# A change to a kernel

A Trainium2 kernel in raw Bass. Each change is traced through the code before it is run; then its result is given, and at the end why.

## The inputs

From the reference program:

~~~python
D_MODEL = 1024
BATCH = 1
SEQ = 1024
DEPTH = 1
DEC_BATCH = 8
DEC_SEQ = 1
PAST_LEN = 8192
PAGE_SIZE = 128
D_ATTN = D_MODEL // 2
D_CONV = D_MODEL // 2
N_HEADS = 8
HEAD_DIM = D_ATTN // N_HEADS
N_KV_HEADS = N_HEADS
N_IDX_HEADS = 8
IDX_DIM = 64
TOPK_MAX = 256
CONV_W = 31
N_BUCKETS = 32
MAX_DISTANCE = 128
Q_BLOCK = 128
EPS = 1e-6
D_IN_PROJ = 2 * D_ATTN + 2 * N_KV_HEADS * HEAD_DIM + N_IDX_HEADS * IDX_DIM + IDX_DIM + N_IDX_HEADS + 3 * D_CONV
kernel_name = "hymba_dsa_conformer_decode_step"
_drawn_inputs = setup_inputs
def setup_inputs(seed: int = 0) -> dict:
    key = jax.random.key(seed)
    ks = jax.random.split(key, 20)
    n_pages = PAST_LEN // PAGE_SIZE
    n_phys = (DEC_BATCH * n_pages * 5) // 4
    nrm = jax.random.normal
    f32 = jnp.float32
    x_prompt = nrm(ks[0], (BATCH, SEQ, D_MODEL), f32)
    x_sample = nrm(ks[1], (DEC_BATCH, DEC_SEQ, D_MODEL), f32)
    cache_k = nrm(ks[2], (DEPTH, n_phys, PAGE_SIZE, N_KV_HEADS, HEAD_DIM), f32)
    cache_v = nrm(ks[3], (DEPTH, n_phys, PAGE_SIZE, N_KV_HEADS, HEAD_DIM), f32)
    cache_k_idx = nrm(ks[4], (DEPTH, n_phys, PAGE_SIZE, IDX_DIM), f32)
    state_conv = 0.5 * nrm(ks[5], (DEPTH, DEC_BATCH, CONV_W - 1, D_CONV), f32)
    page_table = jax.random.permutation(ks[6], n_phys)[:DEC_BATCH * n_pages].reshape(DEC_BATCH, n_pages).astype(jnp.int32)
    rel_bias = 0.5 * nrm(ks[7], (N_BUCKETS, N_HEADS), f32)
    norm_g = 1.0 + 0.05 * nrm(ks[8], (DEPTH, D_MODEL), f32)
    w_in = nrm(ks[9], (DEPTH, D_MODEL, D_IN_PROJ), f32) * (D_MODEL ** -0.5)
    q_norm_g = 1.0 + 0.05 * nrm(ks[10], (DEPTH, HEAD_DIM), f32)
    k_norm_g = 1.0 + 0.05 * nrm(ks[11], (DEPTH, HEAD_DIM), f32)
    dw_w = nrm(ks[12], (DEPTH, CONV_W, D_CONV), f32) * (CONV_W ** -0.5)
    dw_b = 0.02 * nrm(ks[13], (DEPTH, D_CONV), f32)
    ln_g = 1.0 + 0.05 * nrm(ks[14], (DEPTH, D_CONV), f32)
    ln_b = 0.02 * nrm(ks[15], (DEPTH, D_CONV), f32)
    w_out = nrm(ks[16], (DEPTH, D_ATTN + D_CONV, D_MODEL), f32) * ((D_ATTN + D_CONV) ** -0.5)
    return {'x_prompt': x_prompt, 'x_sample': x_sample, 'cache_k': cache_k, 'cache_v': cache_v,
            'cache_k_idx': cache_k_idx, 'state_conv': state_conv, 'page_table': page_table,
            'rel_bias': rel_bias, 'norm_g': norm_g, 'w_in': w_in, 'q_norm_g': q_norm_g,
            'k_norm_g': k_norm_g, 'dw_w': dw_w, 'dw_b': dw_b, 'ln_g': ln_g, 'ln_b': ln_b,
            'w_out': w_out}
def setup_inputs(seed=0):
    import zlib
    import numpy as np
    out = dict(_drawn_inputs(seed))
    spreads = {}
    factors = {'rel_bias': 3.054, 'q_norm_g': 8.0, 'dw_b': 5.588, 'ln_g': 3.714, 'ln_b': 8.0}
    for name, (base, spread) in spreads.items():
        noise = np.random.default_rng([zlib.crc32(name.encode()), seed]).standard_normal(out[name].shape)
        drawn = base * np.exp(spread * noise) if base else spread * noise
        out[name] = jnp.asarray(drawn.astype(out[name].dtype))
    for name, factor in factors.items():
        out[name] = (out[name] * factor).astype(out[name].dtype)
    return out
~~~

## The kernel

This version passes the check below. Parts that the changes do not touch are left out, as marked.

~~~python
import concourse.bass as bass
from concourse import mybir
F32 = mybir.dt.float32
BF16 = mybir.dt.bfloat16
U16 = mybir.dt.uint16
U32 = mybir.dt.uint32
I32 = mybir.dt.int32
ALU = mybir.AluOpType
ACT = mybir.ActivationFunctionType
AXX = mybir.AxisListType.X
P = 128
D = 1024
KC = D // P
SEQ = 1024
NT = SEQ // P
NB = 8
ROWS = SEQ + NB
H = 8
HD = 64
DA = H * HD
TOPK = 256
PAST = 8192
PAGE = 128
# ... lines 24 to 26 left out
CW = 31
# ... lines 28 to 30 left out
EPS = 1e-6
BAND = 2 * P
# ... lines 33 to 39 stand in the diff
    import numpy as np
    n = np.arange(0, PAST + 1)
# ... lines 42 to 91 left out
class PsumPlan:
    def __init__(self, nc, units):
        self.units = units
        self.fs = {u: nc.alloc_semaphore(f"psum_full_{u}") for u in units}
        self.ds = {u: nc.alloc_semaphore(f"psum_drained_{u}") for u in units}
# ... lines 97 to 99 left out
        before = [(self.ds[u], self.n[u]) for u in self.units if self.n[u] and self.units[u] & self.units[unit]]
# ... lines 101 to 103 left out
    def full(self, tag):
        u, n = self.at[tag]
        return self.fs[u], n
    def drained(self, tag):
        u, n = self.at[tag]
        return self.ds[u], n
    def fill_sem(self, tag):
        return self.fs[self.at[tag][0]]
    def drain_sem(self, tag):
        return self.ds[self.at[tag][0]]
def build(nc, offs, x_prompt, x_sample, cache_k, cache_v, cache_ki, state_conv, page_table, rel_bias, norm_g,
# ... lines 115 to 117 left out
    scd = nc.dram_tensor("decode_scores", [NB * PAST], F32, kind="Internal").ap()
    tpd = nc.dram_tensor("bias_rows", [H, P * FW], F32, kind="Internal").ap()
# ... lines 120 to 129 left out
    def sb(name, shape, dt, off=None):
        return nc.alloc_sbuf_tensor_at(name, shape, dt, offset=region(nbytes(shape, dt)) if off is None else off)
# ... lines 132 to 134 left out
    rV = region(NT * 512 * 4)
    rQI = region(4 * SEQ * 4)
    rGC = region(4 * SEQ * 4)
# ... lines 138 to 140 left out
    rTP = region(H * BAND * 4)
    rKV = region(8256)
# ... lines 143 to 147 left out
    sgj = sb("sgj", [P, 4, SEQ], BF16, rQK)
    qT = sb("qT", [P, 4, SEQ], F32, rQK)
    meq = sb("meq", [P, SEQ], BF16, rQK + 13408)
    lnsq = sb("lnsq", [P, 4, SEQ], F32, rQK)[:, :, 0:512]
# ... lines 152 to 158 stand in the diff
    drelu = sb("drelu", [P, 2, 512], F32, rGC + 8192)
    Qb = sb("Qb", [P, 4, 2, 4, 8], F32, rGC + 12288)
    Wb = sb("Wb", [P, 4, 4, 4], F32, rGC + 13312)
    wrep = sb("wrep", [NB, 16, 8], F32, rGC + 13568)
    rows34 = sb("rows34", [CW + 3, 512], F32, rGC + 14080)
    kiS = sb("kiS", [NB, HD], F32, rGC + 16128)
    ctmp = sb("ctmp", [P, 2, SEQ], F32, rGC)
    gcT = sb("gcT", [P, 4, SEQ], F32, rGC)
    zsr = sb("zsr", [NB, 4, 512], F32, rGC)
    mk = sb("mk", [P, 2, 512], F32, rGC + 8192)
    stN = sb("stN", [120, 2, 512], F32, rGC + 8192)
# ... lines 170 to 176 stand in the diff
    oneh = sb("oneh", [NBK, FW], F32, rSC)
    selnew = sb("selnew", [NB, P], F32, rSC + 1536)
    SC = sb("SC", [P, 4480], F32, rSC)
    kiT = sb("kiT", [P, SEQ], F32, rKI)
# ... lines 181 to 188 stand in the diff
    srow = sb("srow", [NB, 512], F32, rKV + 6176)
    KVr = sb("KVr", [P, 3, 512], F32, rKV)
# ... lines 191 to 207 left out
    def sk(name, shape, dt):
        o = kat[0]
        kat[0] += (nbytes(shape, dt) + 31) // 32 * 32
# ... lines 211 to 217 stand in the diff
    mcum = sb("mcum", [P, SEQ], U16, rQZ)
    rSD = region((SEG + 1) * 4)
# ... lines 220 to 226 left out
    ident = const("ident")
# ... lines 228 to 236 left out
    wI = sb("wI", [P, NT, 8], F32)
    sT = sb("sT", [P, 4, 4, NB], F32)
    sx = sb("sx", [P, 4, NB], F32)
# ... lines 240 to 259 left out
    dsc = sb("dsc", [P, 8], F32)
    ix = sk("ix", [P, 8, 16], F32)
# ... lines 262 to 277 left out
    def sc(i):
        a = sum((j + 1) * P for j in range(2, i))
        return SC[:, a:a + (i + 1) * P]
    ps = nc.alloc_psum_tensor("ps", [P, 8, 512], F32)
# ... lines 282 to 284 left out
    plan = PsumPlan(nc, units)
    bank = {u: min(b) for u, b in units.items()}
    def pt(tag):
        return ps[:, bank[plan.at[tag][0]], :]
    def pair_of(tag, n):
        b = bank[plan.at[tag][0]]
        return ps[:, b:b + 2, :].rearrange("p b n -> p (b n)")[:, 0:n]
    sem = nc.alloc_semaphore
# ... lines 293 to 309 left out
    ul_out = sem("ul_out")
    tp_out = sem("tp_out")
    tp_in = sem("tp_in")
# ... lines 313 to 316 left out
    ct_used = sem("ct_used")
    cleared = sem("cleared")
    qb_ready = sem("qb_ready")
    wb_ready = sem("wb_ready")
    snew_ready = sem("snew_ready")
# ... lines 322 to 328 stand in the diff
    cand_ready = sem("cand_ready")
    act_counted = sem("act_counted")
# ... lines 331 to 346 stand in the diff
    exp_done = sem("exp_done")
    pv_done = sem("pv_done")
# ... lines 349 to 359 left out
    THIRD = ROWS // 3
    PIECES = 12
    QI_PIECES = [2, 5, 8, 11, 0, 1, 3, 4, 6, 7, 9, 10]
    def piece_rows(m):
        a = m % 3 * THIRD
# ... lines 365 to 371 stand in the diff
    DVE_BLOCKS = (5, 3)
    NA = len(ACT_BLOCKS)
    DVE_CHUNKS = [0, 1, 2, 3]
    NTAP = len(DVE_CHUNKS) * CW
    K_FROM = 2
    AT = {"state": 16, "conv": 19, "mean": 21, "squares": 22, "variance": 25, "spread": 25, "silu": 26, "gate": 28,
          "own_flag": 28, "own_logit": 32, "logits": 33, "rows": 34, "exp": 36, "probs": 37, "columns": 38, "own_prob": 39,
          "own_value": 40, "mix": 57}
    V_AT = [42, 46, 50, 54]
    Y = [(t, half) for t in list(range(NT - 1, 0, -1)) + [NT, 0] for half in range(2)]
# ... lines 382 to 391 stand in the diff
    block.__enter__()
    @block.tensor
    def _(pe):
        seen = {}
        def wait(s, v):
            if seen.get(s.name, 0) < v:
                seen[s.name] = v
                pe.wait_ge(s, v)
        def begin(tag, unit):
            for s, v in plan.take(tag, unit):
                wait(s, v)
            return pt(tag)
        def mm(out, lhsT, rhs, start=True, stop=True):
            return nc.tensor.matmul(out, lhsT, rhs, start=start, stop=stop)
        def tr(out, in_, n=P):
            return nc.tensor.transpose(out, in_, ident[0:n, 0:n])
        wait(const_in, 16)
        for t in range(NT):
            wait(x_normed, t + 1)
            for half in range(2):
# ... lines 412 to 414 left out
                last.then_inc(plan.fill_sem(("xt", t, half)), 1)
# ... lines 416 to 419 left out
        last.then_inc(plan.fill_sem(("xt", NT, 0)), 1)
# ... lines 421 to 424 left out
        last.then_inc(plan.fill_sem("chw"), 1)
        ring = [0]
        def natural(g, t):
# ... lines 428 to 433 left out
            o = begin(("z", g, t), f"b{ring[0] % 4}")
            ring[0] += 1
# ... lines 436 to 446 stand in the diff
            last.then_inc(plan.fill_sem(("zt", g, m)), 1)
        def back_to_rows(g):
            for m in range(2, PIECES, 3):
                wait(*plan.drained(("zt", g, m)))
            o = begin(("z", g, NT), f"b{ring[0] % 4}")
            ring[0] += 1
            for c in range(4):
                last = tr(o[0:NB, c * P:(c + 1) * P], sx[:, c, :])
            last.then_inc(plan.fill_sem(("z", g, NT)), 1)
        def ki_transpose(t):
            wait(*plan.drained(("z", "kw", t)))
            o = begin(("kt", t), f"b{4 + t % 2}")
            tr(o[:, 0:P], kiN[:, t, :, :].rearrange("p a d -> p (a d)")).then_inc(plan.fill_sem(("kt", t)), 1)
        for t in range(NT + 1):
            natural("kw", t)
# ... lines 462 to 464 left out
        wait(small_in, 16 * 6)
# ... lines 466 to 481 stand in the diff
            for pb in range(4):
                for db in range(2):
                    for h in range(H):
                        a = (db * 8 + h) * 4
                        last = mm(o[32 * pb:32 * pb + 32, a:a + 4], srow[:, h * HD + db * 32:h * HD + db * 32 + 32],
                                  const("selpb", NB)[:, pb * 4:pb * 4 + 4])
            last.then_inc(plan.fill_sem("Qb"), 1)
            wait(wb_ready, 1)
            o = begin("Wb", "b5")
            mm(o[:, 0:16], wrep[:].rearrange("b a h -> b (a h)"), const("selpb", NB)).then_inc(plan.fill_sem("Wb"), 1)
        def own_score():
# ... lines 493 to 514 stand in the diff
            o = begin(("dw", n), "b7")
# ... lines 516 to 522 stand in the diff
                src = ct[:, ch % 4].rearrange("p (j d c) -> p d j c", d=2, c=32)
# ... lines 524 to 549 stand in the diff
            transposed("ga", m)
        for m in range(PIECES):
            transposed("gc", m)
        def equal_before():
            wait(made["equals_counted"], 1)
            o = begin("eqoff", "b6")
            mm(o[:, 0:1], const("strict"), dC[:, SEG:SEG + 1]).then_inc(plan.fill_sem("eqoff"), 1)
        def chosen_before():
            wait(made["chosen_counted"], 1)
            o = begin("off", "b7")
            mm(o[:, 0:1], const("strict"), dC[:, SEG:SEG + 1]).then_inc(plan.fill_sem("off"), 1)
        def rank_row(s):
            wait(made["rank_selectors"], 1)
# ... lines 563 to 565 left out
            mm(o[:, :], OH[r:r + 32, b % 2, tl * P:(tl + 1) * P], dM[r:r + 32, 0:SEG]).then_inc(plan.fill_sem(("gr", s)), 1)
        def rank_pages(q):
# ... lines 568 to 572 left out
            last.then_inc(plan.fill_sem(("pages", q)), 1)
        def norm_transpose(n):
# ... lines 575 to 581 left out
            last.then_inc(plan.fill_sem(("tr", g, t)), 1)
# ... lines 583 to 632 left out
        def scores(p):
# ... lines 634 to 638 left out
            L = (i + 1) * P
# ... lines 640 to 655 left out
            last.then_inc(plan.fill_sem(("pt", n, grp)), 1)
# ... lines 657 to 787 left out
    def _(act):
        def copy(out, in_, tag, scale=1.0, func=ACT.Copy):
            act.wait_ge(*plan.full(tag))
            nc.scalar.activation(out, in_, func, scale=scale).then_inc(plan.drain_sem(tag), 1)
# ... lines 792 to 795 left out
        for t in range(NT + 1):
            act.wait_ge(x_in[t], 16)
            src = xn[:, t, :] if t < NT else xs[:, :]
# ... lines 799 to 810 left out
        for t in range(NT + 1):
            tag = ("z", "kw", t)
            act.wait_ge(*plan.full(tag))
            if t < NT:
                nc.scalar.activation(kiN[:, t], pt(tag)[:, 0:HD].unsqueeze(1).broadcast_to([P, 2, HD]), ACT.Copy)
                nc.scalar.activation(wI[:, t, :], pt(tag)[:, HD:HD + 8], ACT.Copy, scale=8 ** -0.5).then_inc(plan.drain_sem(tag), 1)
            else:
                nc.scalar.activation(kiS[:, :], pt(tag)[0:NB, 0:HD], ACT.Copy)
                nc.scalar.activation(wS[:, :], pt(tag)[0:NB, HD:HD + 8], ACT.Copy, scale=8 ** -0.5).then_inc(plan.drain_sem(tag), 1)
# ... lines 820 to 823 left out
        def sample_row(g, func):
            j = ROW_GROUPS.index(g)
            if j == 1:
                act.wait_ge(snew_ready, 1)
            tag = ("z", g, NT)
            act.wait_ge(*plan.full(tag))
            nc.scalar.activation(srow[:, :], pt(tag)[0:NB, :], func).then_inc(plan.drain_sem(tag), 1)
            act.wait_ge(*plan.drained(tag))
            nc.scalar.activation(ss[0:NB, 15:16], ss[0:NB, 14:15], ACT.Copy).then_inc(srow_done, 1)
        def piece_out(g, m, dst, sdst, func):
            a, n = piece_rows(m)
            tag = ("zt", g, m)
            if n < THIRD:
# ... lines 837 to 860 stand in the diff
                act.wait_ge(scd_out[n // 2 % 2], 64 * (n // 4))
            nc.scalar.activation(sc16[n // 2 % 2][:, :, n % 2, :], pt(("dw", n))[0:16, :].rearrange("p (j c) -> p c j", c=32),
# ... lines 863 to 868 stand in the diff
            act.wait_ge(drelu_done, n + 1)
            nc.scalar.activation(ss[0:NB, 15:16], ss[0:NB, 14:15], ACT.Copy).then_inc(plan.drain_sem(("ds", n)), 1)
            if n >= 1:
# ... lines 872 to 906 stand in the diff
                else:
                    copy(V[:, m, :], pt(("z", g, m)), ("z", g, m))
            if g == "ga":
                a, n = piece_rows(m)
                piece_out(g, m, gaT[:, m // 3, a:a + n], sT[:, 2], ACT.Silu)
            if g == "gc":
# ... lines 913 to 918 stand in the diff
                s = sc(i)
# ... lines 920 to 928 left out
        def norm_out(n):
            g, t = NORMED[n]
            if t < NT:
                dst = kT if g == "k" else qT
                if n == NT + 1:
                    act.wait_ge(made["key_bias"], 1)
# ... lines 935 to 937 left out
                copy(dst[:, :, t * P:(t + 1) * P], pt(("tr", g, t)).rearrange("p (c n) -> p c n", c=4), ("tr", g, t),
                     scale=1.0 if g == "k" else -HD ** -0.5)
# ... lines 940 to 968 left out
        def exps(n):
            i, h = STEPS[n]
            L = (i + 1) * P
# ... lines 972 to 1007 left out
    def _(v):
        steps = [0]
        vec = nc.vector
# ... lines 1011 to 1036 left out
        for ch in range(8):
# ... lines 1038 to 1042 left out
        v.wait_ge(*plan.drained(("z", "kw", NT)))
        vec.tensor_copy(wrep[:], wS[:, :].unsqueeze(1).broadcast_to([NB, 16, 8])).then_inc(wb_ready, 1)
# ... lines 1045 to 1052 stand in the diff
            for m in range(lo, hi):
                c, j = DVE_CHUNKS[m // CW], m % CW
                if m == 0:
                    v.wait_ge(uzero_done, 1)
# ... lines 1057 to 1063 stand in the diff
                    ins = vec.tensor_scalar(acc_, src, chw[:, c, 0:1], chw[:, c, CW:CW + 1], ALU.mult, ALU.add)
# ... lines 1065 to 1081 stand in the diff
            src = pt("Qb")[r, 0:64].rearrange("p (d h a) -> p a d h", d=2, h=8)
            last = vec.tensor_copy(Qb[r, :, :, pb, :], src)
            if pb == 3:
                last.then_inc(plan.drain_sem("Qb"), 1)
# ... lines 1086 to 1088 left out
        vec.memset(dsc[:, 3:4], 0.0).then_inc(qb_ready, 1)
        v.wait_ge(*plan.full("Wb"))
        vec.tensor_tensor(Wb[:].rearrange("p a b c -> p b a c"), pt("Wb")[:, 0:16].rearrange("p (b a) -> p b a", b=4).unsqueeze(3).broadcast_to([P, 4, 4, 4]),
# ... lines 1092 to 1098 stand in the diff
        link(vec.tensor_tensor(sn[:, 0:8], sn[:, 0:8], wS[:, :], ALU.mult))
# ... lines 1100 to 1121 stand in the diff
            v.wait_ge(causal_done, i - 1)
        def count(op, against, first):
# ... lines 1124 to 1173 left out
        def mask(j):
            s = rows[j]
            L = s.shape[1]
# ... lines 1177 to 1186 left out
        vec.tensor_tensor_scan(dC[:], dE[:], dE[:], 0.0, ALU.add, ALU.max).then_inc(made["equals_counted"], 1)
# ... lines 1188 to 1193 left out
            vec.tensor_tensor_scan(dC[:], dM[:], dM[:], 0.0, ALU.add, ALU.max).then_inc(made["chosen_counted"], 1)
# ... lines 1195 to 1231 left out
            vec.tensor_copy(idx[:], acc).then_inc(made["cache_rows"], 1)
# ... lines 1233 to 1235 left out
            vec.tensor_copy(isn8[:], isnew[:, 8:16].unsqueeze(2).broadcast_to([P, 8, 8])).then_inc(made["own_key_flags"], 1)
# ... lines 1237 to 1239 left out
        def key_bias(h):
# ... lines 1241 to 1246 left out
        def norm(n):
# ... lines 1248 to 1256 left out
            if n >= 2:
                g2, t2 = NORMED[n - 2]
                if t2 < NT:
                    v.wait_ge(*plan.full(("tr", g2, t2)))
                if g2 == "k":
                    v.wait_ge(zn_out[n % 2], zn_stored(n - 2))
            vec.tensor_tensor(o, z, nrs[0:r, :].unsqueeze(2).broadcast_to([r, H, HD]), ALU.mult).then_inc(plan.drain_sem(("z", g, t)), 1)
            v.wait_ge(*plan.drained(("z", g, t)))
            gain = gqB[0:r, 0 if g == "k" else 1, :].unsqueeze(1).broadcast_to([r, H, HD])
            dst = zq[:, :].rearrange("p (h d) -> p h d", h=H) if (g, t) == ("q", NT) else o
            vec.tensor_tensor(dst, o, gain, ALU.mult).then_inc(zn_ready, 1)
        def center(n, tag, c_ap, w):
            v.wait_ge(*plan.full(("mn", tag)))
            m = pt(("mn", tag))[:, 0:w].unsqueeze(1).broadcast_to([P, 4, w])
            vec.tensor_tensor(c_ap, c_ap, m, ALU.subtract).then_inc(plan.drain_sem(("mn", tag)), 1)
            v.wait_ge(*plan.drained(("mn", tag)))
            vec.memset(dsc[:, 5:6], 0.0).then_inc(lnc, 1)
        def spread(tag, c_ap, w, r, t):
# ... lines 1275 to 1278 left out
            vec.tensor_tensor(c_ap, c_ap, r.unsqueeze(1).broadcast_to([P, 4, w]), ALU.mult).then_inc(plan.drain_sem(("vr", tag)), 1)
            v.wait_ge(*plan.drained(("vr", tag)))
            vec.memset(dsc[:, 6:7], 0.0).then_inc(lnn, 1)
        def gate(n, c_ap, g_ap, out):
            v.wait_ge(lna, n + 1)
# ... lines 1284 to 1291 stand in the diff
                chosen()
            if n == 1:
# ... lines 1294 to 1308 left out
            if n == 14:
                for half in range(2):
                    tag = ("vc", half)
                    v.wait_ge(*plan.full(tag))
                    vec.tensor_scalar(ss[:, 4 * half:4 * half + 4], pt(tag)[:, 0:4], EPS, None, ALU.add).then_inc(plan.drain_sem(tag), 1)
                    v.wait_ge(*plan.drained(tag))
                rsqrt(rst[:, 0:8], ss[:, 0:8], rtm[:, 0:8])
                vec.memset(dsc[:, 4:5], 0.0).then_inc(made["row_scales"], 1)
        def decode_piece(n):
            if n == 11:
# ... lines 1319 to 1324 left out
                vec.scalar_tensor_tensor(pn8[:, 0:8], pn8[:, 0:8], HD ** -0.5, rb0[:, :], ALU.mult, ALU.add).then_inc(made["own_logit"], 1)
# ... lines 1326 to 1438 left out
        def minimum(n):
            i, h = STEPS[n]
            L = (i + 1) * P
# ... lines 1442 to 1453 left out
            vec.tensor_tensor_reduce(out=Pm[:, n % 3, 0:L], in0=s, in1=m, scale=1.0, scalar=3.0e38, op0=ALU.add, op1=ALU.min,
                                     accum_out=mn[:, n % 4:n % 4 + 1]).then_inc(plan.drain_sem(("S", n)), 1)
# ... lines 1456 to 1471 left out
        for u in range(sum(1 for a in Y_ADD if a < len(STEPS)), len(Y)):
            residual(u)
# ... lines 1474 to 1480 stand in the diff
        def load_cached(n):
            for ch in range(4 * n, 4 * n + 4):
                if n == 0:
                    for t in range(NT):
                        for half in range(2):
                            g.wait_ge(*plan.full(("xt", t, half)))
                else:
                    g.wait_ge(ct_ready, ch - 3)
                pool.indirect_dma_start(out=cin[:, ch % 4, :], out_offset=None, in_=pages_ap,
                                        in_offset=bass.IndirectOffsetOnAxis(ap=pidx[:, ch % 8, ch // 8:ch // 8 + 1], axis=0),
                                        bounds_check=NPHYS * 8 - 1, oob_is_err=False).then_inc(cin_in[ch % 4], 16)
# ... lines 1492 to 1516 stand in the diff
        def fetch(src, col, dst, done):
            pool.indirect_dma_start(out=dst, out_offset=None, in_=src.rearrange("a n k h d -> (a n k) (h d)"),
                                    in_offset=bass.IndirectOffsetOnAxis(ap=idx[:, col:col + 1], axis=0),
                                    bounds_check=NPHYS * PAGE - 1, oob_is_err=False).then_inc(done, 16)
        g.wait_ge(made["cache_rows"], 1)
        for k in range(2):
            g.wait_ge(zn_out[k], zn_stored(16 + k))
            g.wait_ge(*plan.full(("tr", "q", k)))
# ... lines 1525 to 1541 left out
    def _(sp):
        nstore = [0]
        def keep(dst, src):
            sp.dma_start(dst, src).then_inc(store, 16)
# ... lines 1546 to 1550 left out
        sp.dma_start(gqB[:, 0, :], kg[0:1, :].broadcast_to([P, HD])).then_inc(small_in, 16)
        sp.dma_start(gqB[:, 1, :], qg[0:1, :].broadcast_to([P, HD])).then_inc(small_in, 16)
        sp.dma_start(oneh[:, :], consts[0:NBK, offs["onehot"][0]:offs["onehot"][0] + FW]).then_inc(small_in, 16)
# ... lines 1554 to 1558 left out
        for j, src in enumerate((dw_w[0], dw_b, ln_g, ln_b)):
            dst = rows34[0:CW, :] if j == 0 else rows34[CW + j - 1:CW + j, :]
            sp.dma_start(dst, src).then_inc(chan_in, 16)
        def load_w(gi):
            g = ORDER[gi]
            a, n = COLS[g]
            if gi >= 2:
                before = ORDER[gi - 2]
                sp.wait_ge(*plan.full(("zt", before, QI_PIECES[-1] if before == "qi" else PIECES - 1) if before in TRANSPOSED else ("z", before, NT)))
            sp.dma_start(W[:, gi % 2, :, 0:n], w_in[0, :, a:a + n].rearrange("(k p) n -> p k n", p=P)).then_inc(w_in_sem[gi % 2], 16)
# ... lines 1569 to 1573 left out
        for t in range(NT + 1):
            sp.wait_ge(*plan.drained(("z", "kw", t)))
        sp.dma_start(ki_p[0, 0].rearrange("(t p) d -> p t d", p=P), kiN[:, :, 0, :]).then_inc(ki_stored, 16)
        sp.dma_start(ki_s[0, :, 0, :], kiS[:, :]).then_inc(ki_stored, 16)
        load_w(2)
        sp.wait_ge(*plan.drained("tp"))
        sp.dma_start(tpd.rearrange("h (p x) -> h p x", p=P), tprow[:, :].unsqueeze(1).broadcast_to([H, P, FW])).then_inc(tp_out, 16)
# ... lines 1581 to 1591 stand in the diff
            pair = n // 2
            for pb in range(4):
                row = 2 * pair + pb // 2
                dst = bass.AP(scd.tensor, row * PAST + (pb % 2) * 32 * PAGE, [[16, 4], [64, 64], [1, 16]])
                sp.dma_start(dst, sc16[pair % 2][4 * pb:4 * pb + 4].rearrange("p c f j -> p (c f) j")).then_inc(scd_out[pair % 2], 16)
# ... lines 1597 to 1602 stand in the diff
            keep(v_p[0, 0, t * P:(t + 1) * P].rearrange("t h d -> t (h d)"), V[:, t, :])
        sp.wait_ge(srow_done, 2)
        sp.dma_start(v_s[0, :, 0].rearrange("b h d -> b (h d)"), srow[:, :]).then_inc(srow_out, 16)
        load_w(6)
        load_w(7)
        sp.wait_ge(made["equals_counted"], 1)
# ... lines 1609 to 1611 left out
        for n, (g, t) in enumerate(NORMED):
            if g == "k":
                sp.wait_ge(zn_ready, n + 1)
                src = zN[0:P if t < NT else NB, n % 2, :]
                if t < NT:
                    dst = k_p[0, 0, t * P:(t + 1) * P].rearrange("t h d -> t (h d)")
                else:
                    dst = k_s[0, :, 0].rearrange("b h d -> b (h d)")
                sp.dma_start(dst, src).then_inc(zn_out[n % 2], 16)
        sp.wait_ge(*plan.full(("z", "q", NT)))
        sp.dma_start(W[:].rearrange("p a k n -> p (a k n)").rearrange("p (k n) -> p k n", n=D), w_out[0].rearrange("(k p) n -> p k n", p=P)).then_inc(wout_in, 16)
        keep(conv_s[0, :, 0:CW - 2, :], state_conv[0, :, 1:CW - 1, :])
        sp.wait_ge(zn_out[0], zn_stored(16))
# ... lines 1625 to 1641 left out
        for u, (t, half) in enumerate(Y):
# ... lines 1643 to 1645 left out
            dst = y_p[0, t * P:(t + 1) * P, cs] if t < NT else y_s[:, 0, cs]
            sp.dma_start(dst, resid[u % 2][0:r, :]).then_inc(y_out[u % 2], 16)
# ... lines 1648 to 1676 left out
~~~

## The check

Each version is built for the chip and then run in the instruction-level simulator with its race detector on. The run must end, and the outputs must be finite and agree with the reference within bounds. A version can fail by a data race, a semaphore race, a deadlock, NaN or inf, wrong values, a read of memory that it has not written, or a refusal by the build. The simulator fills memory that was never written with NaN and refuses most reads of bytes that still belong to an earlier tile. The race detector takes semaphore waits and drains, with what follows from them, as order. Queue order serves between TensorE's matmuls and transposes, except in the row-tile case below; on another engine it does not order a compute instruction's write after an earlier compute instruction's read, whatever the distance. It also counts as data races, when nothing orders them, two engines on one PSUM bank and 32-partition quadrant, reads included; two matmuls from different row tiles of one tiling mode into one bank and quadrant; and two Pool instructions in which different Q7 cores both read or both write the same 16 partitions, the cores being counted from each operand's start partition. A wait on an engine's compute instruction covers its earlier compute instructions. Most reads of SBUF or PSUM bytes last written under another tensor's name are refused, padding included.

## Change 1, to the kernel above

~~~diff
--- before.py
+++ after.py
@@ -33,7 +33,7 @@
 FW = 3 * P
 COLS = {"q": (0, 512), "k": (512, 512), "v": (1024, 512), "ga": (1536, 512), "qi": (2048, 512),
         "kw": (2560, 72), "glua": (2632, 512), "glub": (3144, 512), "gc": (3656, 512)}
-ORDER = ["kw", "glub", "glua", "qi", "v", "ga", "gc", "k", "q"]
+ORDER = ["kw", "qi", "glub", "glua", "v", "ga", "gc", "k", "q"]
 TRANSPOSED = {"qi", "glub", "glua", "ga", "gc"}
 def bucket_edges():
     import math
@@ -152,7 +152,6 @@
     kT = sb("kT", [P, 4, SEQ], F32, rQK + 16384)
     V = sb("V", [P, NT, 512], F32, rV)
     qiT = sb("qiT", [P, 4, SEQ], F32, rQI)
-    glua_r = sb("glua_r", [P, 2, 512], F32, rV + 12288)
     gaT = sb("gaT", [P, 4, SEQ], F32, rQI)
     gB = sb("gB", [P, D], F32, rGC)
     kiN = sb("kiN", [P, NT, 2, HD], F32, rGC + 4096)
@@ -170,7 +169,7 @@
     stT = sb("stT", [P, 4, 240], F32, rGC + 12288)
     tprow = sb("tprow", [H, FW], F32, rV)
     sqj = sb("sqj", [P, D], F32, rV + 12288)
-    relu = sb("relu", [P, 2, 1024], F32, rV)
+    relu = sb("relu", [P, 4, 512], F32, rV)
     sc16 = [sb("sc16a", [16, 32, 2, 16], F32, rKV), sb("sc16b", [16, 32, 2, 16], F32, rV + 8192)]
     uT = sb("uT", [P, 4, CW - 1 + SEQ], F32, rU)
     conv = uT[:, :, CW - 1:CW - 1 + SEQ]
@@ -181,8 +180,7 @@
     TP = sb("TP", [P, H, BAND], F32, rTP)
     zN = sb("zN", [P, 2, 512], F32, rKV)
     nsq = sb("nsq", [P, 512], F32, rKV + 4096)
-    ulast = sb("ulast", [CW - 1, 512], F32, rKV)
-    unew = sb("unew", [NB, 512], F32, rKV + 4096)
+    ulast = sb("ulast", [CW - 1, 512], F32, rKV + 4096)
     xs = sb("xs", [NB, D], F32, rKV)
     eqm = sb("eqm", [P, SEQ], BF16, rKV)
     junk = sb("junk", [P, SEQ], BF16, rKV + 4096)
@@ -211,7 +209,7 @@
         assert kat[0] <= rKI + SEQ * 4
         return sb(name, shape, dt, o)
     rQZ = region(4 * P * 4)
-    qz = sb("qz", [P, 2, 2, P], F32, rQZ)
+    unew = sb("unew", [NB, 512], F32, rQZ)
     resid = [sb("resid0", [P, 512], F32, rQZ), sb("resid1", [P, 512], F32, rKV + 6144)]
     vrow = sb("vrow", [P, 512], F32, rSC + 12800)
     vslot = [KVr[:, 0, :], KVr[:, 1, :], KVr[:, 2, :], vrow[:, :]]
@@ -322,7 +320,6 @@
     drelu_done = sem("drelu_done")
     scd_out = [sem(f"scd_out{i}") for i in range(2)]
     sd_in = sem("sd_in")
-    qz_ready = sem("qz_ready")
     relu_used = sem("relu_used")
     causal_done = sem("causal_done")
     masks_done = sem("masks_done")
@@ -331,16 +328,14 @@
     pool_step = sem("pool_step")
     ki_stored = sem("ki_stored")
     uzero_done = sem("uzero_done")
-    last_rows_read = sem("last_rows_read")
     un_out = sem("un_out")
-    u_done = sem("u_done")
     taps_done = sem("taps_done")
     chain_s = sem("dve_chain")
     zs_in = sem("zs_in")
     vv_in = [sem(f"vv_in{i}") for i in range(4)]
     st_in = sem("st_in")
     made = {n: sem(n) for n in (
-        "equals_counted", "chosen_counted", "rank_selectors", "cache_rows", "own_key_flags", "key_bias", "decode_u", "decode_conv", "own_logit",
+        "equals_counted", "chosen_counted", "rank_selectors", "cache_rows", "own_key_flags", "key_bias", "decode_u_rows", "decode_u", "decode_conv", "own_logit",
         "logits", "logit_max", "logits_exp", "probs", "probs_cleared", "own_value", "row_masked", "row_scales", "keys_used")}
     kv_in = [sem(f"kv_in{i}") for i in range(3)]
     v_used = sem("v_used")
@@ -365,7 +360,17 @@
         return a, min(THIRD, SEQ - a)
     RANKED = [(b, tl) for tl in range(2) for par in range(2) for b in range(par, NB, 2)]
     STEPS = [(i, h) for i in range(NT - 1, -1, -1) for h in range(H)]
-    INDEX_STEPS = [(i, h) for i in range(2, NT) for h in range(H)]
+    CHUNKS = [(i, hp, a) for i in range(2, NT) for hp in range(H // 2) for a in range(0, (i + 1) * P, 512)]
+    def width(n):
+        i, hp, a = CHUNKS[n]
+        return min(512, (i + 1) * P - a)
+    GLU = [(g, m) for c in range(4) for g in ("glub", "glua") for m in range(3 * c, 3 * c + 3)]
+    CACHED_SLOT = [2 * n - 3 for n in range(8)]
+    def chunks_in(s):
+        return range(s * len(CHUNKS) // len(GLU), (s + 1) * len(CHUNKS) // len(GLU))
+    TAPS_IN = [0] * 6 + [1] * 6 + [3] * 12
+    TAPS_EARLY = 80
+    EVACUATED_EARLY = 7
     DURING_SEARCH = [("v", m) for m in range(9)] + [("ga", m) for m in range(PIECES)] + [("gc", m) for m in range(PIECES)]
     BITS = 31
     ACT_BLOCKS = (7, 6, 4, 2)
@@ -382,10 +387,8 @@
     YEARLY = 8
     Y_FROM, Y_RATE = 34, 2
     Y_ADD = [Y_FROM + (8 * u + 7) // Y_RATE + 1 for u in range(YEARLY)]
-    def cached_before(n):
-        return min(8, (n + 1) // 5)
     def evacuated_after(r):
-        return min(len(DURING_SEARCH), (r + 1) * 33 // 32)
+        return min(len(DURING_SEARCH), EVACUATED_EARLY + r + 1)
     def zn_stored(n):
         return 16 * sum(1 for j in range(n % 2, n + 1, 2) if NORMED[j][0] == "k")
     block = nc.Block()
@@ -436,11 +439,11 @@
             for k in range(KC):
                 last = mm(o[0:rows, 0:n], xT[:, k, t * P:t * P + rows], W[:, gi % 2, k, 0:n], k == 0, k == KC - 1)
             last.then_inc(plan.fill_sem(("z", g, t)), 1)
-        def transposed(g, m):
+        def transposed(g, m, banks=4):
             gi = ORDER.index(g)
             wait(w_in_sem[gi % 2], 16 * (gi // 2 + 1))
             c, a = m // 3, m % 3 * THIRD
-            o = begin(("zt", g, m), f"b{ring[0] % 4}")
+            o = begin(("zt", g, m), f"b{ring[0] % banks}")
             ring[0] += 1
             for k in range(KC):
                 last = mm(o[:, 0:THIRD], W[:, gi % 2, k, c * P:(c + 1) * P], xT[:, k, a:a + THIRD], k == 0, k == KC - 1)
@@ -466,16 +469,10 @@
         o = begin("tp", "b4")
         mm(o[0:H, 0:FW], rb[0:NBK, 0:H], oneh[:, :]).then_inc(plan.fill_sem("tp"), 1)
         def last_rows(c):
-            wait(u_done, 3 * c + 3)
-            o = begin("cp", "b6") if c == 0 else pt("cp")
-            last = tr(o[0:CW - 1, c * P:(c + 1) * P], uT[:, c, SEQ:SEQ + CW - 1])
-            last.then_inc(plan.fill_sem("cp") if c == 3 else last_rows_read, 1)
-        for c in range(4):
-            for g in ("glub", "glua"):
-                for m in range(3 * c, 3 * c + 3):
-                    transposed(g, m)
-            if c >= 1:
-                last_rows(c - 1)
+            for m in range(3 * c, 3 * c + 3):
+                wait(*plan.drained(("zt", "glua", m)))
+            o = begin(("cp", c), "b7")
+            tr(o[0:CW - 1, 0:P], uT[:, c, SEQ:SEQ + CW - 1]).then_inc(plan.fill_sem(("cp", c)), 1)
         def index_operands():
             wait(srow_done, 1)
             o = begin("Qb", "b4")
@@ -493,22 +490,6 @@
             wait(snew_ready, 1)
             o = begin("sn", "b6")
             mm(o[:, 0:1], selnew[:, :], sn[:, 8:9]).then_inc(plan.fill_sem("sn"), 1)
-        for j, m in enumerate(QI_PIECES):
-            transposed("qi", m)
-            if j == 1:
-                last_rows(3)
-            if j == 4:
-                back_to_rows("qi")
-            if j == 5:
-                wait(made["decode_u"], 1)
-                o = begin("urow", "b7")
-                for c in range(4):
-                    last = tr(o[0:NB, c * P:(c + 1) * P], sT[:, 1, c, :])
-                last.then_inc(plan.fill_sem("urow"), 1)
-            if j == 6:
-                index_operands()
-            if j == 9:
-                own_score()
         def weigh(n):
             wait(drelu_done, n + 1)
             wait(*plan.drained("Wb"))
@@ -516,7 +497,7 @@
             mm(o[0:16, :], Wb[:, n // 2].rearrange("p a b -> p (a b)"), drelu[:, n % 2, :]).then_inc(plan.fill_sem(("dw", n)), 1)
         def cached(n):
             wait(qb_ready, 1)
-            o = begin(("ds", n), f"b{4 + n % 2}")
+            o = begin(("ds", n), "b6")
             for g in range(4):
                 ch = n * 4 + g
                 wait(ct_ready, ch + 1)
@@ -524,26 +505,46 @@
                 for db in range(2):
                     last = mm(o[32 * g:32 * g + 32, :], Qb[:, n // 2, db].rearrange("p a h -> p (a h)"), src[:, db],
                               db == 0, db == 1)
-                last.then_inc(ct_used, 1)
-            nc.tensor.matmul(ps[0:1, 6, 0:1], ident[0:1, 0:1], ident[0:1, 0:1], start=True, stop=True) \
-                .then_inc(plan.fill_sem(("ds", n)), 1)
+                last.then_inc(ct_used if g < 3 else plan.fill_sem(("ds", n)), 1)
             if n >= 1:
                 weigh(n - 1)
             if n == 7:
                 weigh(7)
-        done = 0
-        for n, (i, h) in enumerate(INDEX_STEPS):
-            wait(qz_ready, n + 1)
-            begin(("ix", i, h), ("SA", "SB")[n % 2])
-            L = (i + 1) * P
-            o = pair_of(("ix", i, h), L)
-            for a in range(0, L, 512):
-                b = min(a + 512, L)
-                last = mm(o[:, a:b], qz[:, h % 2, n // 2 % 2, :], kiT[:, a:b])
-            last.then_inc(plan.fill_sem(("ix", i, h)), 1)
-            while done < cached_before(n):
-                cached(done)
-                done += 1
+        def index_scores(n):
+            i, hp, a = CHUNKS[n]
+            for m in range(PIECES):
+                wait(*plan.drained(("zt", "qi", m)))
+            for t in range(i + 1):
+                wait(*plan.drained(("kt", t)))
+            for e in range(2):
+                begin(("ix", n, e), f"b{2 + 2 * (n % 2) + e}")
+            for e in range(2):
+                r = slice(64 * e, 64 * e + 64)
+                mm(pt(("ix", n, e))[:, 0:width(n)], qiT[r, hp, i * P:(i + 1) * P], kiT[r, a:a + width(n)]).then_inc(plan.fill_sem(("ix", n, e)), 1)
+        for j, m in enumerate(QI_PIECES):
+            transposed("qi", m)
+            if j == 4:
+                back_to_rows("qi")
+            if j == 6:
+                index_operands()
+            if j == 9:
+                own_score()
+            if j >= 10:
+                cached(j - 10)
+        for s, (g, m) in enumerate(GLU):
+            transposed(g, m, 2)
+            for n in chunks_in(s):
+                index_scores(n)
+            if s in CACHED_SLOT:
+                cached(CACHED_SLOT.index(s))
+            if s % 6 == 1 and s > 6:
+                last_rows(s // 6 - 1)
+        last_rows(3)
+        wait(made["decode_u"], 1)
+        o = begin("urow", "b7")
+        for c in range(4):
+            last = tr(o[0:NB, c * P:(c + 1) * P], sT[:, 1, c, :])
+        last.then_inc(plan.fill_sem("urow"), 1)
         for t in range(NT + 1):
             natural("v", t)
         for m in range(PIECES):
@@ -837,24 +838,6 @@
                 act.wait_ge(*plan.full(tag))
                 nc.scalar.activation(sdst[:, m // 3, :], pt(tag)[:, n:THIRD], func)
             copy(dst, pt(tag)[:, 0:n], tag, func=func)
-        for c in range(4):
-            for m in range(3 * c, 3 * c + 3):
-                a, n = piece_rows(m)
-                piece_out("glub", m, uT[:, c, CW - 1 + a:CW - 1 + a + n], sT[:, 0], ACT.Sigmoid)
-            for m in range(3 * c, 3 * c + 3):
-                a, n = piece_rows(m)
-                if m >= 2:
-                    act.wait_ge(u_done, m - 1)
-                piece_out("glua", m, glua_r[:, m % 2, 0:n], sT[:, 1], ACT.Copy)
-        for j, m in enumerate(QI_PIECES):
-            a, n = piece_rows(m)
-            if j == 2:
-                copy(ulast[:, :], pt("cp")[0:CW - 1, :], "cp")
-            if j == 5:
-                sample_row("qi", ACT.Copy)
-            if j == 6:
-                copy(unew[:, :], pt("urow")[0:NB, :], "urow")
-            piece_out("qi", m, qiT[:, m // 3, a:a + n], sx, ACT.Copy)
         def scores_out(n):
             act.wait_ge(*plan.full(("dw", n)))
             if n >= 4:
@@ -863,6 +846,7 @@
                                  ACT.Copy).then_inc(plan.drain_sem(("dw", n)), 1)
         def cached_out(n):
             act.wait_ge(*plan.full(("ds", n)))
+            act.wait_ge(ct_used, 3 * (n + 1))
             if n >= 2:
                 act.wait_ge(*plan.full(("dw", n - 2)))
             nc.scalar.activation(drelu[:, n % 2, :], pt(("ds", n)), ACT.Relu, scale=HD ** -0.5).then_inc(drelu_done, 1)
@@ -872,35 +856,40 @@
                 scores_out(n - 1)
             if n == 7:
                 scores_out(7)
-        def index_query(n):
-            i, h = INDEX_STEPS[n]
-            r = 64 * (h % 2)
-            if n >= 4:
-                act.wait_ge(*plan.full(("ix",) + INDEX_STEPS[n - 4]))
-            nc.scalar.activation(qz[r:r + 64, h % 2, n // 2 % 2, :], qiT[r:r + 64, h // 2, i * P:(i + 1) * P], ACT.Copy).then_inc(qz_ready, 1)
-        done = 0
-        act.wait_ge(pool_step, 1)
-        for m in QI_PIECES[-4:]:
-            act.wait_ge(*plan.drained(("zt", "qi", m)))
-        for n in range(4):
-            index_query(n)
+        for j, m in enumerate(QI_PIECES):
+            a, n = piece_rows(m)
+            if j == 5:
+                sample_row("qi", ACT.Copy)
+            piece_out("qi", m, qiT[:, m // 3, a:a + n], sx, ACT.Copy)
+            if j >= 10:
+                cached_out(j - 10)
+        def index_relu(n):
+            for e in range(2):
+                tag = ("ix", n, e)
+                u = 2 * n + e
+                act.wait_ge(*plan.full(tag))
+                if u >= 4:
+                    act.wait_ge(relu_used, u - 3)
+                nc.scalar.activation(relu[:, u % 4, 0:width(n)], pt(tag)[:, 0:width(n)], ACT.Relu, scale=HD ** -0.5).then_inc(plan.drain_sem(tag), 1)
+        def last_rows_out(c):
+            copy(ulast[:, c * P:(c + 1) * P], pt(("cp", c))[0:CW - 1, 0:P], ("cp", c))
         act.wait_ge(tp_out, 16)
-        for n, (i, h) in enumerate(INDEX_STEPS):
-            tag = ("ix", i, h)
-            L = (i + 1) * P
-            act.wait_ge(*plan.full(tag))
-            if n >= 2:
-                act.wait_ge(relu_used, n - 1)
-            nc.scalar.activation(relu[:, n % 2, 0:L], pair_of(tag, L), ACT.Relu, scale=HD ** -0.5).then_inc(plan.drain_sem(tag), 1)
-            if n + 4 < len(INDEX_STEPS):
-                index_query(n + 4)
-            while done < cached_before(n):
-                cached_out(done)
-                done += 1
+        for s, (g, m) in enumerate(GLU):
+            a, n = piece_rows(m)
+            if g == "glub":
+                piece_out("glub", m, uT[:, m // 3, CW - 1 + a:CW - 1 + a + n], sT[:, 0], ACT.Sigmoid)
+            for n in chunks_in(s):
+                index_relu(n)
+            if s in CACHED_SLOT:
+                cached_out(CACHED_SLOT.index(s))
+            if s % 6 == 1 and s > 6:
+                last_rows_out(s // 6 - 1)
+        last_rows_out(3)
+        copy(unew[:, :], pt("urow")[0:NB, :], "urow")
         def evacuate(g, m):
             if g == "v":
                 if m == 0:
-                    act.wait_ge(relu_used, len(INDEX_STEPS))
+                    act.wait_ge(relu_used, 2 * len(CHUNKS))
                     act.wait_ge(scd_out[1], 128)
                 if m == NT:
                     sample_row(g, ACT.Copy)
@@ -913,6 +902,9 @@
                 a, n = piece_rows(m)
                 piece_out(g, m, gcT[:, m // 3, a:a + n], sT[:, 3], ACT.Silu)
         ev = 0
+        while ev < EVACUATED_EARLY:
+            evacuate(*DURING_SEARCH[ev])
+            ev += 1
         for r in range(BITS + 1):
             act.wait_ge(cand_ready, r + 1)
             for j, i in enumerate(ACT_BLOCKS):
@@ -1045,8 +1037,10 @@
         def cached_turn(n):
             for ch in range(4 * n, 4 * n + 4):
                 v.wait_ge(cin_in[ch % 4], 16 * (ch // 4 + 1))
-                if ch >= 4:
-                    v.wait_ge(ct_used, ch - 3)
+                if ch >= 4 and ch % 4 < 3:
+                    v.wait_ge(ct_used, 3 * (n - 1) + ch % 4 + 1)
+                elif ch >= 4:
+                    v.wait_ge(*plan.full(("ds", n - 1)))
                 vec.transpose(ct[:, ch % 4, :], cin[:, ch % 4, :]).then_inc(ct_ready, 1)
         cached_turn(0)
         def taps(lo, hi):
@@ -1057,7 +1051,8 @@
                     v.wait_ge(*plan.drained("chw"))
                     v.wait_ge(ki_stored, 32)
                 if j == 0:
-                    v.wait_ge(u_done, 3 * c + 3)
+                    for k in range(3 * c, 3 * c + 3):
+                        v.wait_ge(*plan.drained(("zt", "glua", k)))
                 src = uT[:, c, j:j + SEQ]
                 acc_ = ctmp[:, m // CW % 2, :]
                 if j == 0:
@@ -1065,17 +1060,9 @@
                 else:
                     v.wait_ge(taps_done, m)
                     if j == CW - 1:
-                        if c < 3:
-                            v.wait_ge(last_rows_read, c + 1)
-                        else:
-                            v.wait_ge(*plan.full("cp"))
+                        v.wait_ge(*plan.full(("cp", c)))
                     ins = vec.scalar_tensor_tensor(conv[:, c, :] if j == CW - 1 else acc_, src, chw[:, c, j:j + 1], acc_, ALU.mult, ALU.add)
                 ins.then_inc(taps_done, 1)
-        taps(0, CW + 24)
-        for g in ("glub", "glua"):
-            v.wait_ge(*plan.drained(("zt", g, PIECES - 1)))
-        vec.tensor_tensor(sT[:, 1], sT[:, 1], sT[:, 0], ALU.mult).then_inc(made["decode_u"], 1)
-        taps(CW + 24, NTAP - 12)
         v.wait_ge(*plan.full("Qb"))
         for pb in range(4):
             r = slice(32 * pb, 32 * pb + 32)
@@ -1092,7 +1079,6 @@
                           const("maskw").rearrange("p (b c) -> p b c", b=4).unsqueeze(2).broadcast_to([P, 4, 4, 4]), ALU.mult).then_inc(plan.drain_sem("Wb"), 1)
         v.wait_ge(srow_done, 1)
         tmp = zN[0:NB, 0, :].rearrange("p (h d) -> p h d", h=H)
-        v.wait_ge(ul_out, 16)
         link(vec.tensor_tensor(tmp, srow[:, :].rearrange("p (h d) -> p h d", h=H), kiS[:, :].unsqueeze(1).broadcast_to([NB, H, HD]), ALU.mult))
         link(vec.reduce_sum(sn[:, 0:8], tmp, AXX))
         link(vec.tensor_scalar(sn[:, 0:8], sn[:, 0:8], 0.0, HD ** -0.5, ALU.max, ALU.mult))
@@ -1100,22 +1086,42 @@
         vec.reduce_sum(sn[:, 8:9], sn[:, 0:8], AXX).then_inc(snew_ready, 1)
         v.wait_ge(*plan.full("sn"))
         vec.tensor_tensor(SD[:, SEG:SEG + 1], pt("sn")[:, 0:1], const("negcol"), ALU.add).then_inc(plan.drain_sem("sn"), 1)
-        taps(NTAP - 12, NTAP)
-        done = 0
-        for n, (i, h) in enumerate(INDEX_STEPS):
-            L = (i + 1) * P
-            v.wait_ge(*plan.drained(("ix", i, h)))
-            if h == 0:
-                vec.tensor_scalar(sc(i), relu[:, n % 2, 0:L], wI[:, i, h:h + 1], None, ALU.mult).then_inc(relu_used, 1)
-            else:
-                v.wait_ge(relu_used, n)
-                vec.scalar_tensor_tensor(sc(i), relu[:, n % 2, 0:L], wI[:, i, h:h + 1], sc(i), ALU.mult, ALU.add).then_inc(relu_used, 1)
-            while done < cached_before(n):
-                done += 1
-                if done < 8:
-                    cached_turn(done)
+        cached_turn(1)
+        def gated(m):
+            c = m // 3
+            a, n = piece_rows(m)
+            d = uT[:, c, CW - 1 + a:CW - 1 + a + n]
+            z = pt(("zt", "glua", m))
+            v.wait_ge(*plan.drained(("zt", "glub", m)))
+            v.wait_ge(*plan.full(("zt", "glua", m)))
+            if n < THIRD:
+                vec.tensor_tensor(sT[:, 1, c, :], z[:, n:THIRD], sT[:, 0, c, :], ALU.mult).then_inc(made["decode_u_rows"], 1)
+            vec.tensor_tensor(d, z[:, 0:n], d, ALU.mult).then_inc(plan.drain_sem(("zt", "glua", m)), 1)
+        def weighted(n):
+            i, hp, a = CHUNKS[n]
+            for e in range(2):
+                u, h = 2 * n + e, 2 * hp + e
+                src, dst = relu[:, u % 4, 0:width(n)], sc(i)[:, a:a + width(n)]
+                v.wait_ge(*plan.drained(("ix", n, e)))
+                if h == 0:
+                    vec.tensor_scalar(dst, src, wI[:, i, 0:1], None, ALU.mult).then_inc(relu_used, 1)
+                else:
+                    v.wait_ge(relu_used, u)
+                    vec.scalar_tensor_tensor(dst, src, wI[:, i, h:h + 1], dst, ALU.mult, ALU.add).then_inc(relu_used, 1)
+        for s, (g, m) in enumerate(GLU):
+            if g == "glua":
+                gated(m)
+            for n in chunks_in(s):
+                weighted(n)
+            if s + 1 in CACHED_SLOT:
+                cached_turn(CACHED_SLOT.index(s + 1))
+            taps(sum(TAPS_IN[:s]), sum(TAPS_IN[:s + 1]))
+        v.wait_ge(made["decode_u_rows"], 4)
+        vec.memset(dsc[:, 7:8], 0.0).then_inc(made["decode_u"], 1)
+        taps(sum(TAPS_IN), TAPS_EARLY)
         rows = [sc(i) for i in ACT_BLOCKS + DVE_BLOCKS] + [SD[:, :]]
         v.wait_ge(sd_in, 16)
+        v.wait_ge(ul_out, 16)
         v.wait_ge(un_out, 16)
         link(vec.memset(c32[:].rearrange("p a b -> p (a b)"), 0.0))
         for i in range(2, NT):
@@ -1284,8 +1290,11 @@
             vec.tensor_tensor(out, c_ap, g_ap, ALU.mult).then_inc(mixc_done, 1)
         def half_of(x, n):
             return x[:, :, n * 512:(n + 1) * 512]
+        rest = NTAP - TAPS_EARLY
         for n in range(len(NORMED)):
             norm(n)
+            if n < 11:
+                taps(TAPS_EARLY + n * rest // 11, TAPS_EARLY + (n + 1) * rest // 11)
             if 2 <= n <= 7:
                 mask(n - 2)
             if n == 0:
@@ -1474,7 +1483,6 @@
     @block.gpsimd
     def _(g):
         pool = nc.gpsimd
-        pool.memset(qz[:].rearrange("p a b n -> p (a b n)"), 0.0).then_inc(pool_step, 1)
         pool.memset(uT[:, :, 0:CW - 1], 0.0).then_inc(uzero_done, 1)
         g.wait_ge(pidx_ready, 1)
         pages_ap = cache_ki.rearrange("a n (c k) d -> (a n c) (k d)", c=8)
@@ -1492,25 +1500,15 @@
         def loaded(n):
             for k in range(4):
                 g.wait_ge(cin_in[k], 16 * n)
-        load_cached(0)
-        load_cached(1)
-        loaded(2)
-        for m in range(PIECES):
-            a, n = piece_rows(m)
-            g.wait_ge(*plan.drained(("zt", "glua", m)))
-            g.wait_ge(*plan.drained(("zt", "glub", m)))
-            d = uT[:, m // 3, CW - 1 + a:CW - 1 + a + n]
-            pool.tensor_tensor(d, d, glua_r[:, m % 2, 0:n], ALU.mult).then_inc(u_done, 1)
-        g.wait_ge(u_done, PIECES)
-        for n in range(2, 8):
+        for n in range(8):
             load_cached(n)
         loaded(8)
         pool.memset(cmask, 0.0).then_inc(pool_step, 1)
-        g.wait_ge(pool_step, 2)
+        g.wait_ge(pool_step, 1)
         pool.affine_select(out=cmask[:, P:2 * P], in_=cmask[:, P:2 * P], compare_op=ALU.is_ge, fill=-MASKED, base=0,
                            pattern=[[-1, P]], channel_multiplier=1).then_inc(pool_step, 1)
         for i in range(2, NT):
-            g.wait_ge(relu_used, (i - 1) * H)
+            g.wait_ge(relu_used, 2 * sum(1 for x in CHUNKS if x[0] <= i))
             d = sc(i)[:, i * P:(i + 1) * P]
             pool.affine_select(out=d, in_=d, compare_op=ALU.is_ge, fill=NEG, base=0, pattern=[[-1, P]],
                                channel_multiplier=1).then_inc(causal_done, 1)
@@ -1581,11 +1579,6 @@
         sp.wait_ge(tp_out, 16)
         sp.dma_start(TP[:], bass.AP(tpd.tensor, P - 1, [[FW - 1, P], [P * FW, H], [1, BAND]])).then_inc(tp_in, 16)
         load_w(3)
-        sp.wait_ge(*plan.drained("cp"))
-        sp.dma_start(conv_p[0, 0], ulast[:, :]).then_inc(ul_out, 16)
-        sp.wait_ge(*plan.drained("urow"))
-        sp.dma_start(conv_s[0, :, CW - 2, :], unew[:, :]).then_inc(un_out, 16)
-        load_w(4)
         for n in range(1, 8, 2):
             for q in (n - 1, n):
                 sp.wait_ge(*plan.drained(("dw", q)))
@@ -1597,6 +1590,12 @@
         sp.wait_ge(scd_out[0], 128)
         sp.wait_ge(scd_out[1], 128)
         sp.dma_start(SD[:, 0:SEG], scd.rearrange("(p n) -> p n", n=SEG)).then_inc(sd_in, 16)
+        load_w(4)
+        for c in range(4):
+            sp.wait_ge(*plan.drained(("cp", c)))
+        sp.dma_start(conv_p[0, 0], ulast[:, :]).then_inc(ul_out, 16)
+        sp.wait_ge(*plan.drained("urow"))
+        sp.dma_start(conv_s[0, :, CW - 2, :], unew[:, :]).then_inc(un_out, 16)
         load_w(5)
         for t in range(NT):
             sp.wait_ge(*plan.drained(("z", "v", t)))
~~~

### Trace

1. Hunks in order.
- ORDER: `qi` becomes group 1, ahead of glub and glua.
- Buffers: `glua_r` and `qz` go. `relu` becomes 4x512 at rV. `ulast` moves to rKV+4096 and `unew` to rQZ.
- Semaphores: `qz_ready`, `last_rows_read` and `u_done` go; `decode_u_rows` comes.
- Schedule tables: CHUNKS, GLU, CACHED_SLOT, TAPS_IN, TAPS_EARLY = 80, EVACUATED_EARLY = 7; `evacuated_after` changes.
- PE: `transposed` takes a bank count. `last_rows` goes per c to b7. `ds` goes to b6 without the closing matmul. Index matmuls are row-split over b2 to b5.
- ACT: qi is first, then GLU slots mixing sigmoid, relu and cached_out; seven evacuations come before the search.
- DVE: new `ct_used` counts, `gated`, `weighted`, and taps split into three places, the last inside the norm loop.
- Pool: the gating multiply goes, loads run straight through, and the causal wait counts chunks.
- SP: load_w(4) and the ulast/unew stores move after the SD load.

2. ORDER and weights. `load_w(2)` (glub) waits on kw's last fill. `load_w(3)` (glua) waits on `("zt","qi",10)`, as `QI_PIECES[-1]` is 10. `load_w(4)` (v) waits on glub piece 11, at slot 20. SP reaches it after the score stores, whose last input dw 7 comes from `cached(7)` at slot 11. No cycle here.

3. Aliases of moved buffers.
- `sc16a` holds 32*2*16*4 = 4096 bytes at rKV; `ulast` starts at 4096 and ends at 6144, below srow at 6176. Disjoint.
- `tmp` in zN no longer waits for `ul_out`. Can sc16a's first write meet it? ACT writes it after dw 0, which PE issues after own_score's `wait(snew_ready, 1)`, after DVE read tmp. Closed.
- `unew` shares rQZ with mcum; `v.wait_ge(un_out, 16)` stands before the search.
- relu ends at rV+8192, where sc16b begins. tprow's bytes are released by `act.wait_ge(tp_out, 16)`.

4. Cached steps. `ct_used` rises 3 per n. For ch = 4 (n = 1) DVE waits for 1, for ch = 6 for 3, and for ch = 7 `full(("ds", 0))`, the fourth group's last matmul. For ch = 31: `full(("ds", 6))`. CACHED_SLOT is [-3,-1,1,...,11], so cached(2) runs at slot 1 and its turn at DVE slot 0; cached(7) at slot 11 and its turn at slot 10. cached(0) and cached(1) run at j = 10 and 11. ACT pairs them with the same slots. DVE's turn for k at slot 2k-4 waits for ds k-1, issued one slot earlier. No cycle.

5. Index chunks. The counts are 4+4+8+8+8+8 = 40; slot 0 holds chunk 0, slot 23 holds 38 and 39. Chunk 0 uses banks 2 and 3, chunk 1 banks 4 and 5. Two row tiles sharing a bank would collide, but e selects different banks, and `begin` waits for earlier drains. kiN duplicates the 64 index columns, so kiT rows 64 to 127 match qiT's odd head. ACT waits relu_used >= u-3 before slot u%4: for u = 4 that is 1, for u = 79 it is 76. Pool's last wait is 2*40 = 80, and evacuate's as well. Accumulation into `dst` waits `relu_used, u`. Counts agree.

6. `gated`. For m = 2, a = 688 and n = 336; the eight sample columns are multiplied first, then the piece in place, and the last instruction raises the drain. Only one input is PSUM, which the Trainium skill's PSUM page permits to VectorE. The sigmoid is waited for by `drained(("zt", "glub", m))`. Drains of b0 and b1 come from ACT for glub and DVE for glua, but PE refills a bank only after the prior drain, so counts rise in order.

7. last_rows. Slots 7, 13 and 19 issue c = 0, 1, 2, then c = 3 follows. Tap j = 30 of c = 0 is m = 30; six taps are done by slot 11, three per slot afterwards, so it falls in slot 20. Its wait on `full(("cp", c))` is met from slot 7. dw on b7 waits for cp's drain, which ACT does in matching order. Closed.

8. Taps and their accumulator. `sum(TAPS_IN)` is 6 + 36 = 42; `taps(42, 80)` runs before the search. The other 44 run under `if n < 11: taps(TAPS_EARLY + n * rest // 11, ...)`, four per norm step. `acc_ = ctmp[:, m // CW % 2, :]`: m = 79 gives c = 2, j = 17, `ctmp[:, 0]`. So a partial sum must survive in `ctmp[:, 0]` through the search, and c = 3 then uses `ctmp[:, 1]`. Who else writes there?

9. `ctmp = sb("ctmp", [P, 2, SEQ], F32, rGC)` and `gcT = sb("gcT", [P, 4, SEQ], F32, rGC)` have the same base: gcT[:, 0] is exactly ctmp[:, 0], 4096 bytes per partition. When is gcT written? DURING_SEARCH has 9 + 12 + 12 = 33 entries; gc entries are 21 to 32. With `7 + r + 1`, the first gc piece is allowed at r = 14 and the last at r = 25, out of rounds 0 to 31. `evacuate` goes straight from `if g == "gc":` to `piece_rows` and `piece_out(g, m, gcT[...])`, with no wait on `taps_done`. Earlier all 124 taps were issued before the search, so the alias was safe; the split removes that.

10. Could the norm loop be before those rounds? It calls `mask(n - 2)` and `chosen()`, which need the search's threshold, and DVE offers each round by `cand_ready`. The norm loop is printed after the counting definitions; the search loop's own lines are left out. ACT does these writes inside rounds 14 to 25, before DVE gets through the later rounds if it uses ACT's counts (`act_counted`). Tap 79 precedes `cand_ready`, so ACT's overwrite is ordered after it too. This looks like an ordered overwrite rather than a race.

11. Consequence. At n = 0, tap m = 80 is a `scalar_tensor_tensor` reading `acc_ = ctmp[:, 0]`. Pieces 0 to 2 of gc (columns 0 to 1023 of c = 0) last wrote those bytes under the name gcT. A read under ctmp's name is refused. Were it allowed, silu gates would enter the convolution and taps would then damage gcT before `gate` uses it.

12. Forecast. The deadlock, bank and count suspicions closed. The certain fault is the convolution accumulator shared with gcT: tap 80 should be refused as reading another tensor's bytes. A race report is the second possibility, should the hidden search lines order less than expected; wrong values come behind.

Verdict before the run: it reads memory that it has not written, or goes out of bounds (chance of passing: 4 in 100).

### Result

The version read memory that it had not written, or went out of bounds.

~~~text
RuntimeError: Attempt to read data for sbuf tensor ctmp_70 (id: 27) accessed memory that's potentially conflicting with
  - gcT_71 (line 131, 
~~~

## Trying a fix

Steps 9 and 11 found it. The message's reader `ctmp_70` is likely tap 80's accumulator, and `gcT_71` the gate pieces evacuated over it. Taps 93 to 123 would also overwrite `gcT[:, 1]`. `TAPS_EARLY` must cover 4 * 31 = 124 taps; delaying the gates would likely deadlock.

~~~diff
--- before.py
+++ after.py
@@ -370,5 +370,5 @@
         return range(s * len(CHUNKS) // len(GLU), (s + 1) * len(CHUNKS) // len(GLU))
     TAPS_IN = [0] * 6 + [1] * 6 + [3] * 12
-    TAPS_EARLY = 80
+    TAPS_EARLY = 4 * CW
     EVACUATED_EARLY = 7
     DURING_SEARCH = [("v", m) for m in range(9)] + [("ga", m) for m in range(PIECES)] + [("gc", m) for m in range(PIECES)]
~~~

Taps 42 to 123 now precede every `cand_ready`, so the first gc write at r = 14 comes after the last use of `ctmp`. `rest` becomes 0 and the norm-loop ranges are empty. The final cp wait is met, since PE issues `last_rows(3)` before it waits for `decode_u`, and `decode_u` precedes these taps. No space is added. The risk is a second fault in the new order of rings, stores or norm steps that the first refusal hid. Chance of passing: 72 in 100.

The patched version passed the check.

The run confirms that finishing the 124 taps before the search clears the fault; the patched version was not run on a chip. It is a cure that gives up the taps' overlap with the norm loop, whose ranges are now empty. "must cover" goes too far: accumulators in free bytes would also do. Of "Taps 93 to 123", tap 123 writes `conv`, not `ctmp[:, 1]`. The deadlock and the order before `cand_ready` rest on left-out lines.

## Why change 1 failed

The rule is the check's: most reads of bytes last written under another tensor's name are refused. Before the change `taps(NTAP - 12, NTAP)` issued the last 12 of the 124 taps ahead of the search, and ACT's gc writes wait on `cand_ready`, so no partial sum was alive when they came.

A chip would be harmed (not run): by the code, silu gates would replace the partial sum.

The trace in hindsight. Steps 8 and 9 decided it: tap 79 leaves its sum in `ctmp[:, 0]`, and `gcT[:, 0]` has the same bytes. Recounted, 42 + 38 + 44 = 124 taps, gc entries 21 to 32 fall in rounds 14 to 25, and there are 40 index chunks. Step 10 rested on left-out search lines when it placed the overwrite before the norm loop; the refusal of a `ctmp` read against `gcT` agrees with that order. It also settles step 12's doubt about a race being reported first. The closings on banks, `ct_used` and `last_rows` are supported by the patched version, which keeps those lines.

To carry over. When a change splits a loop whose accumulator shares bytes with other tensors, list every tensor that overlaps those bytes, whatever its base. Check that none of them is written there while a partial sum is still needed, and that the later part does not overwrite one that is still to be read.
